# A change to a kernel

A Trainium2 kernel in Tile. Each change is traced through the code before it is run; then its result is given, and at the end why.

## The inputs

From the reference program:

~~~python
D_MODEL = 1024
BATCH = 1
SEQ = 2048
DEPTH = 1
GRID_W = 64
CTX_LEN = 256
HG_DIM = 128
HG_WIDTH = D_MODEL // 2
HG_HEADS = HG_WIDTH // HG_DIM
MLP_WIDTH = D_MODEL - HG_WIDTH
MLP_HEADS = 4
MLP_DIM = MLP_WIDTH // MLP_HEADS
MLP_CHUNK = 128
SCAN_CHUNK = 32
MIX_WIDTH = HG_WIDTH + MLP_WIDTH
PROJ_WIDTH = 5 * HG_WIDTH + 2 * MLP_WIDTH
D_FF = 2816
CONV_W = 3
EPS = 1e-6
kernel_name = "hybrid_hgrn2_gmlp_dit_prefix"
_drawn_inputs = setup_inputs
def setup_inputs(seed: int = 0) -> dict:
    key = jax.random.key(seed)
    ks = jax.random.split(key, 22)
    nrm = jax.random.normal
    L, D, F = DEPTH, D_MODEL, D_FF
    return {
        "x": nrm(ks[0], (BATCH, SEQ, D), jnp.float32),
        "c": nrm(ks[1], (BATCH, D), jnp.float32),
        "ctx": nrm(ks[2], (BATCH, CTX_LEN, D), jnp.float32),
        "c_ctx": nrm(ks[3], (D,), jnp.float32),
        "w_ada": nrm(ks[4], (L, D, 6 * D), jnp.float32) * (0.5 * D ** -0.5),
        "b_ada": nrm(ks[5], (L, 6 * D), jnp.float32) * 0.02,
        "norm_mix": 1.0 + 0.1 * nrm(ks[6], (L, D), jnp.float32),
        "norm_ffn": 1.0 + 0.1 * nrm(ks[7], (L, D), jnp.float32),
        "w_in": nrm(ks[8], (L, D, PROJ_WIDTH), jnp.float32) * D ** -0.5,
        "lb_logits_fwd": nrm(ks[9], (L, HG_WIDTH), jnp.float32),
        "lb_logits_bwd": nrm(ks[10], (L, HG_WIDTH), jnp.float32),
        "hg_norm": 1.0 + 0.1 * nrm(ks[11], (L, HG_WIDTH), jnp.float32),
        "sgu_norm_g": 1.0 + 0.1 * nrm(ks[12], (L, MLP_WIDTH), jnp.float32),
        "sgu_norm_b": 0.02 * nrm(ks[13], (L, MLP_WIDTH), jnp.float32),
        "w_spatial": nrm(ks[14], (L, MLP_HEADS, MLP_CHUNK, MLP_CHUNK), jnp.float32) * MLP_CHUNK ** -0.5,
        "b_spatial": 1.0 + 0.1 * nrm(ks[15], (L, MLP_HEADS, MLP_CHUNK), jnp.float32),
        "w_out": nrm(ks[16], (L, MIX_WIDTH, D), jnp.float32) * MIX_WIDTH ** -0.5,
        "w_up": nrm(ks[17], (L, D, 2 * F), jnp.float32) * D ** -0.5,
        "conv_w": nrm(ks[18], (L, CONV_W, CONV_W, F), jnp.float32) / CONV_W,
        "conv_b": 0.02 * nrm(ks[19], (L, F), jnp.float32),
        "w_down": nrm(ks[20], (L, F, D), jnp.float32) * F ** -0.5,
        "norm_final": 1.0 + 0.1 * nrm(ks[21], (D,), jnp.float32),
    }
def setup_inputs(seed=0):
    import zlib
    import numpy as np
    out = dict(_drawn_inputs(seed))
    spreads = {}
    factors = {'ctx': 200.0,
     'c_ctx': 123.725,
     'hg_norm': 3.737,
     'sgu_norm_g': 3.804,
     'sgu_norm_b': 25.181,
     'b_spatial': 3.641,
     'conv_b': 8.0}
    for name, (base, spread) in spreads.items():
        noise = np.random.default_rng([zlib.crc32(name.encode()), seed]).standard_normal(out[name].shape)
        drawn = base * np.exp(spread * noise) if base else spread * noise
        out[name] = __import__('jax').numpy.asarray(drawn.astype(out[name].dtype))
    for name, factor in factors.items():
        out[name] = (out[name] * factor).astype(out[name].dtype)
    return out
~~~

## The kernel

This version passes the check below. Parts that the changes do not touch are left out, as marked.

~~~python
from contextlib import ExitStack
import numpy as np
import concourse.bass as bass
from concourse import mybir
from concourse.masks import make_identity
from concourse._compat import with_exitstack
F32 = mybir.dt.float32
F32R = mybir.dt.float32r
BF16 = mybir.dt.bfloat16
U8 = mybir.dt.uint8
AF = mybir.ActivationFunctionType
ALU = mybir.AluOpType
PSUM = bass.MemoryType.PSUM
DRAM = bass.MemoryType.DRAM
P = 128
D = 1024
NK = D // P
SEQ = 2048
TH = SEQ // 2
NCH = TH // P
CTX = 256
HW = 512
NH = 4
FF = 2816
NF = FF // P
GW = 64
RH = TH // GW
EPS = 1e-6
LV = [1, 2, 4, 8, 16, 32, 64]
AL = 512
def level_masks():
    i = np.arange(P)
    m = []
    for b in LV:
        same = (i[:, None] // (2 * b)) == (i[None, :] // (2 * b))
        opp = (i[:, None] // b) != (i[None, :] // b)
        m.append(same & opp)
    m.append(np.eye(P, dtype=bool))
    return np.ascontiguousarray(np.stack(m, 1).reshape(P, 8 * P).astype(np.float32))
def view(t, off, dims):
    return bass.AP(t.tensor, t.offset + off, [list(t.ap[0])] + [list(d) for d in dims])
class Tensor:
    def __init__(self, engine):
        self.engine, self.t = engine, 0.0
    def matmul(self, out, lhsT, rhs, **kw):
        n = 1
        for _, count in rhs.ap[1:]:
            n *= count
        self.t += n / 2400 + 0.0135 if rhs.dtype == F32R else 2 * max(0.112, n / 1200 + 0.005)
        return self.engine.matmul(out, lhsT, rhs, **kw)
    def transpose(self, out, in_, identity):
        self.t += 0.109
        return self.engine.transpose(out, in_, identity)
@with_exitstack
def tile_trunk(ctx, tc, x, c, cx, c_ctx, w_ada, b_ada, norm_mix, norm_ffn, w_in, hg_norm, sgu_g, sgu_b,
               w_sp, b_sp, w_out, w_up, conv_w, conv_b, w_down, norm_final, masks, out):
    nc = tc.nc
    V, S, G, T = nc.vector, nc.scalar, nc.gpsimd, Tensor(nc.tensor)
    ld = nc.sync.dma_start
    st = nc.sync.dma_start
    x = x[0]
    w_ada, w_in, w_out, w_up, w_down = w_ada[0], w_in[0], w_out[0], w_up[0], w_down[0]
    cst = ctx.enter_context(tc.tile_pool(name="cst", bufs=1))
    dr = ctx.enter_context(tc.tile_pool(name="dr", bufs=1, space=DRAM))
    ident = cst.tile([P, P], F32, name="ident")
    make_identity(nc, ident)
    ones = cst.tile([P, P], F32, name="ones")
    G.memset(ones, 1.0)
    vec = cst.tile([P, 50], F32, name="vec")
    taps = cst.tile([P, 9 * NF], F32, name="taps")
    mhalf = cst.tile([P, 8], F32, name="mhalf")
    G.memset(mhalf, -0.5)
    nmix, nffn, hgn, sgg, sgb, cvb = (vec[:, 0:8], vec[:, 8:16], vec[:, 16:20], vec[:, 20:24], vec[:, 24:28], vec[:, 28:50])
    a1 = cst.tile([P, 2, 8], F32, name="a1")
    s1 = cst.tile([P, 2, 8], F32, name="s1")
    a2 = cst.tile([P, 8], F32, name="a2")
    s2 = cst.tile([P, 8], F32, name="s2")
    cs2 = cst.tile([P, 8, 2], F32, name="cs2")
    g_d = dr.tile([2, D], F32, name="g_d")
    oT_d = [dr.tile([P, NK, TH], F32, name=f"oT{hh}") for hh in range(2)]
    xh_d = dr.tile([P, NK, TH], F32, name="xh_d")
    xl_d = dr.tile([P, NK, TH], F32, name="xl_d")
    wo_d = dr.tile([P, NK, 2, D], F32, name="wo_d")
    xn_d = [dr.tile([P, D], F32, name=f"xn{i}") for i in range(2 * NCH)]
    def rstd(pool, ss, n, scale, bias=EPS):
        r = pool.tile([P, 8], F32, tag="rs", name="rs")
        G.tensor_scalar(out=r[:, :n], in0=ss, scalar1=scale, scalar2=bias, op0=ALU.mult, op1=ALU.add)
        r2 = pool.tile([P, 8], F32, tag="rs2", name="rs2")
        G.tensor_tensor(out=r2[:, :n], in0=r[:, :n], in1=mhalf[:, :n], op=ALU.pow)
        return r2
    def split(hi, lo, raw, eng=None):
        S.copy(hi, raw)
        (eng or G).tensor_sub(lo, raw, hi.bitcast(F32))
    def mm3(ps, lhi, llo, rhi, rlo, first, last):
        T.matmul(ps, lhi, rhi, start=first, stop=False)
        T.matmul(ps, lhi, rlo, start=False, stop=False)
        T.matmul(ps, llo, rhi, start=False, stop=last)
    class Pump:
        def __init__(self):
            self.tasks, self.soon, self.at = [], [], 0.0
        def add(self, g):
            self.tasks.append(g)
        def later(self, fn, wait):
            self.soon.append((T.t + wait, fn))
        def step(self):
            while self.tasks:
                try:
                    wait = next(self.tasks[0])
                except StopIteration:
                    self.tasks.pop(0)
                    continue
                self.at = T.t + wait
                return
        def slot(self):
            due = [fn for at, fn in self.soon if at <= T.t]
            self.soon = [e for e in self.soon if e[0] > T.t]
            for fn in due:
                fn()
            if self.tasks and T.t >= self.at:
                self.step()
        def drain(self):
            while self.tasks:
                self.step()
        def flush(self):
            while self.soon:
                todo, self.soon = self.soon, []
                for _, fn in todo:
                    fn()
    hg_q, bg_q = Pump(), Pump()
    def slot():
        hg_q.slot()
        bg_q.slot()
    es1, esh, esw = ExitStack(), ExitStack(), ExitStack()
    with es1:
        ps = es1.enter_context(tc.tile_pool(name="ps1", bufs=1, space=PSUM, reuse_waits="tile"))
        p1 = es1.enter_context(tc.tile_pool(name="p1", bufs=1, reuse_waits="tile"))
        pm = es1.enter_context(tc.tile_pool(name="pm", bufs=1, reuse_waits="tile"))
        ph = esh.enter_context(tc.tile_pool(name="ph", bufs=1, side="right", reuse_waits="tile"))
        xh = p1.tile([P, NK, TH], F32R, name="xh", align_bytes=AL)
        xl = p1.tile([P, NK, TH], F32R, name="xl", align_bytes=AL)
        wsT = pm.tile([P, NH, P], F32, name="wsT")
        rh = pm.tile([P, NH, P], F32, name="rh")
        msk = pm.tile([P, 8, P], U8, name="msk")
        hf = [pm.tile([P, P], F32, name=f"hf{h}") for h in range(NH)]
        hb = [pm.tile([P, P], F32, name=f"hb{h}") for h in range(NH)]
        tb0 = [pm.tile([P, NCH], F32, name=f"tb0_{h}") for h in range(NH)]
        def bank(tag):
            return ps.tile([P, 512], F32, tag=tag, name=tag, bufs={"pj": 3, "sc": 2, "mi": 3}[tag])
        def raw_tile():
            return p1.tile([P, D], F32, tag="raw", name="raw", bufs=3)
        w_n = [0]
        def load_w_in(col):
            raw = raw_tile().rearrange("p (k c) -> p k c", c=P)
            ld(raw, w_in[:, col:col + P].rearrange("(k p) c -> p k c", p=P))
            hi = p1.tile([P, NK, P], F32R, tag="whi", name="whi", bufs=2, align_bytes=AL)
            lo = p1.tile([P, NK, P], F32R, tag="wlo", name="wlo", bufs=2, align_bytes=AL)
            w_n[0] += 1
            split(hi, lo, raw, V if w_n[0] < 12 and w_n[0] % 2 else G)
            return hi, lo
        def x_norm(xs, tiles, n):
            ss = pm.tile([P, 8], F32, tag="xss", name="xss", bufs=2)
            for i in range(n):
                jk = pm.tile([P, D], BF16, tag="xjk", name="xjk")
                ld(xs[i], tiles[i])
                S.activation(jk, xs[i], AF.Square, accum_out=ss[:, i:i + 1])
            r = rstd(pm, ss[:, :n], n, 1.0 / D)
            for i in range(n):
                V.tensor_scalar(out=xs[i], in0=xs[i], scalar1=r[:, i:i + 1], scalar2=None, op0=ALU.mult)
        def x_mod(pt, which, k, hi, lo, n, eng):
            fl = pm.tile([P, 512], F32, tag="sig", name="xfl", bufs=2)
            V.tensor_scalar(out=fl[:, :n], in0=pt, scalar1=a1[:, which, k:k + 1], scalar2=s1[:, which, k:k + 1],
                            op0=ALU.mult, op1=ALU.add)
            split(hi, lo, fl[:, :n], eng)
        def rows_of(src, t0, n):
            return [src[(t0 + i) * P:(t0 + i + 1) * P, :] for i in range(n)]
        cc = pm.tile([P, 8, 2], F32, name="cc")
        ld(cc[:, :, 0], c[0].rearrange("(p k) -> p k", k=8))
        ld(cc[:, :, 1], c_ctx.rearrange("(p k) -> p k", k=8))
        sg = pm.tile([P, 8, 2], F32, name="sg")
# ... lines 180 to 184 left out
        def ctx_rows():
            x_norm(xc, rows_of(cx[0], 0, 2), 2)
            for k in range(NK):
                for i in range(2):
                    o = (k % 2) * 256 + i * P
                    T.transpose(pct[k // 2][:, o:o + P], xc[i][:, k * P:(k + 1) * P], ident)
        xg = [ph.tile([P, D], F32, tag=t, name="xg", bufs=2) for t in ("vt", "vt", "sgt", "sgt")]
        for e in range(8):
            wt = ph.tile([P, 8, 256], F32, tag="K" if e % 3 else "Q", name="wt", bufs=2 if e % 3 else 1, align_bytes=AL)
            ld(wt, wv[:, :, e * 256:(e + 1) * 256])
            if e == 0:
                rows = ph.tile([2, 2 * D], F32, tag="F", name="rows", align_bytes=AL)
                ld(rows, b_ada[0:1, :2 * D].broadcast_to([2, 2 * D]))
            if e == 3:
                vr = pm.tile([50, P], F32, tag="gu", name="vr", bufs=2)
# ... lines 200 to 221 left out
        chl = ph.tile([P, NK, CTX], F32R, tag="F", name="ch", align_bytes=AL)
        cll = ph.tile([P, NK, CTX], F32R, tag="Q", name="cl", align_bytes=AL)
# ... lines 224 to 226 left out
        def x_first(g0, xs):
            for k in range(NK):
                pt = bank("mi")
                for i in range(4):
                    T.transpose(pt[:, i * P:(i + 1) * P], xs[i][:, k * P:(k + 1) * P], ident)
                sl = slice(g0 * P, g0 * P + 512)
                x_mod(pt, 0, k, xh[:, k, sl], xl[:, k, sl], 512, V if k % 2 else G)
                if k % 2:
                    yield 1.6
        done = set()
        def x_start():
            xk = [ph.tile([P, 2, D], F32, tag="K", name="xk", bufs=2, align_bytes=AL) for i in range(2)]
            xs = [xk[i // 2][:, i % 2, :] for i in range(4)]
            yield from x_first(0, xg)
            done.add("x0a")
            x_norm(xs, rows_of(x, 4, 4), 4)
            yield 2.0
            yield from x_first(4, xs)
        def x_second():
            xk = ph.tile([P, 2, D], F32, tag="K", name="xk2", bufs=2, align_bytes=AL)
            sp = ph.tile([P, 4, 512], F32R, tag="K", name="sp", bufs=2, align_bytes=AL)
# ... lines 248 to 265 left out
        def misc():
            for l in range(0, 8, 4):
                mf = pm.tile([P, 4, P], F32, tag="gu", name="mf", bufs=2)
# ... lines 269 to 271 left out
            wsr = pm.tile([P, NH, P], F32, tag="nt", name="wsr", bufs=2)
            ld(wsr, w_sp[0].rearrange("h p q -> p h q"))
            bsb = pm.tile([P, NH, P], F32, tag="nt", name="bsb", bufs=2)
# ... lines 275 to 289 left out
            for i in range(2):
                tr = pm.tile([99, P], F32, tag="nt", name="tr", bufs=2)
# ... lines 292 to 296 left out
        def level_update(arr, W, B, tot, kk):
            n = W // (2 * B)
            nb = W // B
            o = view(arr, 0, [[2 * B, n], [W + B, 2], [1, B]])
            if kk:
                t = view(tot, nb + 1, [[2, n], [-(nb + 1), 2], [0, B]])
            else:
                t = view(tot, 1, [[2, n], [nb - 1, 2], [0, B]])
            V.tensor_mul(o, o, t)
        def next_tot(tot, W, B):
            nb = W // B
            od = B in (1, 4, 16, 64)
            t2 = ph.tile([P, 2 * (W // (2 if od else 4))], F32, tag=f"T{int(od)}", name="tot")
            t2 = t2[:, :nb].rearrange("p (d n) -> p d n", d=2)
            V.tensor_mul(t2, tot[:, :, 0::2], tot[:, :, 1::2])
            return t2
        def run_banks(banks, peek=None):
            keys = [(b[0], b[2]) for b in banks]
            cols = list(dict.fromkeys(keys))
# ... lines 316 to 318 left out
            for i, (col, n0, n, sink, pre) in enumerate(banks):
# ... lines 320 to 336 left out
                if keys[i] not in keys[i + 1:]:
                    nxt.pop(keys[i])
        def tile_banks(col, sink, W=TH, pre=None):
            return [(col, n0, min(512, W), sink, pre if n0 == 0 else None) for n0 in range(0, W, 512)]
        def sink_gate(F, K, d_t, d_k):
            def f(n0, n, pj):
                S.activation(F[:, d_t, n0:n0 + n], pj, AF.Sigmoid)
                S.activation(K[:, d_k, n0:n0 + n], pj, AF.Sigmoid, scale=-1.0)
            return f
        def sink_gate_x(F, K, d_t, d_k):
            def f(n0, n, pj):
                S.activation(F[:, d_t, n0:n0 + n], pj, AF.Sigmoid)
                if d_k == 0:
                    o = view(K, n0, [[2, n // 2], [TH + 1, 2]])
                else:
                    o = view(K, n0 + TH, [[2, n // 2], [1 - TH, 2]])
                S.activation(o, pj.rearrange("p (m h) -> p m h", h=2), AF.Sigmoid, scale=-1.0)
            return f
        def level_keys(K, B, tot):
            W, nb = TH, TH // B
            K2 = ph.tile([P, 2, W], F32, tag="K", name="K2", bufs=2, align_bytes=AL)
# ... lines 358 to 374 left out
        def sink_v(vt):
            def f(n0, n, pj):
                vc = pm.tile([P, 512], F32, tag="vv", name="vv", bufs=2)
                S.copy(vc[:, :n], pj)
                def g():
                    pt = bank("mi")
                    for i in range(n // P):
                        T.transpose(pt[:, i * P:(i + 1) * P], vc[:, i * P:(i + 1) * P], ident)
                    S.copy(vt[:, n0:n0 + n], pt[:, :n])
                hg_q.later(g, 2.2)
            return f
        def ctx_state(h, F, K, vt):
# ... lines 387 to 396 left out
            kt = ph.tile([P, 512], F32, tag="on", name="ckt", bufs=2)
# ... lines 398 to 404 left out
            for d, dst in ((0, hf[h]), (1, hb[h])):
                a, b = (0, 1) if d == 0 else (1, 0)
                t = ph.tile([P, P], F32, tag="cdh", name="cdh", bufs=2)
# ... lines 408 to 411 left out
        def need(q, what):
            while what not in done:
                assert q.tasks
                q.step()
        def marked(g, what):
            yield from g
            done.add(what)
        cS = ph.tile([P, 4, CTX], F32, tag="S", name="cS")
        cf = ph.tile([P, NCH + 1, P], F32, tag="fs", name="cf")
        cb = ph.tile([P, NCH + 1, P], F32, tag="bst", name="cb")
# ... lines 422 to 429 left out
            def pre(h=h):
                if h >= 2:
                    need(hg_q, ("ctx", h - 2))
                if h:
                    F, K, vt = sets[(h - 1) % 2]
                    hg_q.add(marked(ctx_state(h - 1, F, K, vt), ("ctx", h - 1)))
# ... lines 436 to 439 left out
        def ctx_last():
            hg_q.add(marked(ctx_state(NH - 1, *sets[1]), ("ctx", NH - 1)))
        qb_d = [dr.tile([P, TH], F32, name=f"qb{h}") for h in range(NH)]
        op_d = [dr.tile([P, TH], F32, name=f"op{h}") for h in range(NH)]
        dh_d = [dr.tile([P, TH], F32, name=f"dh{h}") for h in range(NH)]
        sg_d = [dr.tile([P, TH], F32, name=f"sg{h}") for h in range(NH)]
        def sgu(hh, h):
            z = {}
            def su(n0, n, pj):
                gu = pm.tile([P, 512], F32, tag="gu", name="gu", bufs=2)
                S.activation(gu, pj, AF.Gelu)
                while n0 not in z:
                    hg_q.flush()
                zt = z.pop(n0)
                G.tensor_mul(zt, zt, gu)
                st(oT_d[hh][:, 4 + h, n0:n0 + n], zt)
            def sv(n0, n, pj):
                gv = pm.tile([P, 512], F32, tag="vv", name="gv", bufs=2)
                S.activation(gv, pj, AF.Gelu)
                def ln():
# ... lines 460 to 462 left out
                    bs = pm.tile([P, 4, 6], F32, tag="bs", name="bs", bufs=2)
                    mv = pm.tile([P, 4, 2], F32, tag="mv", name="mv", bufs=2)
# ... lines 465 to 468 left out
                    nt = pm.tile([P, 512], F32, tag="nt", name="nt", bufs=2)
# ... lines 470 to 472 left out
                    def mix():
                        pz = bank("mi")
                        for i in range(4):
                            T.matmul(pz[:, i * P:(i + 1) * P], nt[:, i * P:(i + 1) * P], wsT[:, h, :],
                                     start=True, stop=True)
                        V.scalar_tensor_tensor(out=nt.rearrange("p (c q) -> p c q", q=P),
                                               in0=pz.rearrange("p (c q) -> p c q", q=P), scalar=sgg[:, h:h + 1],
                                               in1=view(rh, h * P, [[0, 4], [1, P]]), op0=ALU.mult, op1=ALU.add)
                        z[n0] = nt
# ... lines 482 to 484 left out
        def o_norm(o):
            ss = ph.tile([P, 4], F32, tag="oss", name="oss", bufs=2)
            for i in range(4):
                jk = ph.tile([P, P], BF16, tag="ojk", name="ojk", bufs=2)
                S.activation(jk, o[:, i * P:(i + 1) * P], AF.Square, accum_out=ss[:, i:i + 1])
            r = rstd(ph, ss, 4, 1.0 / P)
            on = ph.tile([P, 512], F32, tag="on", name="on", bufs=2)
            V.tensor_mul(on.rearrange("p (c q) -> p c q", q=P), o.rearrange("p (c q) -> p c q", q=P),
                         view(r, 0, [[1, 4], [0, P]]))
            return on
        def o_gate(hh, h, g0, on, sg):
            pt = bank("mi")
            for i in range(4):
                T.transpose(pt[:, i * P:(i + 1) * P], on[:, i * P:(i + 1) * P], ident)
            ot = pm.tile([P, 512], F32, tag="ot", name="ot", bufs=2)
            V.scalar_tensor_tensor(out=ot, in0=pt, scalar=hgn[:, h:h + 1], in1=sg[:, g0:g0 + 512],
                                   op0=ALU.mult, op1=ALU.mult)
            st(oT_d[hh][:, h, g0:g0 + 512], ot)
# ... lines 503 to 515 left out
        def hg(hh, h, F, K, qs, vt, sgt):
            kd = ph.tile([P, TH], F32, tag="T1", name="kd")
            G.tensor_add(kd, K[:, 0, :], K[:, 1, :])
            Q = ph.tile([P, 2, TH], F32, tag="Q", name="Q", align_bytes=AL)
# ... lines 520 to 522 left out
            sc = ph.tile([P, NCH, P], F32, tag="S", name="sc")
# ... lines 524 to 532 left out
            for l, B in enumerate(LV):
# ... lines 534 to 546 left out
                K = level_keys(K, B, tot)
                tot = next_tot(tot, TH, B)
                yield 4.2
            kt = ph.tile([P, 2, TH], F32, tag="K", name="kt", bufs=2, align_bytes=AL)
# ... lines 551 to 559 left out
            fs = ph.tile([P, NCH + 1, P], F32, tag="fs", name="fs")
            bs_ = ph.tile([P, NCH + 1, P], F32, tag="bst", name="bs_")
# ... lines 562 to 579 left out
            for g in range(0, NCH, 4):
# ... lines 581 to 591 left out
                else:
                    ot = pm.tile([P, 512], F32, tag="ot", name="op", bufs=2)
# ... lines 594 to 601 left out
        def deferred(h):
            t = ph.tile([P, 2, TH], F32, tag="Q", name="Qb", align_bytes=AL)
            Qb, sgt = t[:, 0, :], t[:, 1, :]
            op = ph.tile([P, TH], F32, tag="S", name="op")
            bs_ = ph.tile([P, NCH + 1, P], F32, tag="bst", name="bs2")
# ... lines 607 to 627 left out
        def ada_block(e):
            col = 2 * D + e * 512
            acc = pm.tile([P, 512], F32, tag="acc", name="acc")
# ... lines 631 to 642 left out
            if e in (0, 1, 6, 7):
                T.matmul(pa[:1, :], ones[:, :1], acc, start=True, stop=True)
                gr = pm.tile([P, 512], F32, tag="ot", name="gr", bufs=2)
# ... lines 646 to 656 left out
        def w_out_ops():
            for k in range(NK):
                for n in range(2):
# ... lines 660 to 665 left out
                    hi = pm.tile([P, 512], F32, tag="acc", name="wo_hi")
# ... lines 667 to 671 left out
        def silu(dst, scale):
            def f(n0, n, pj):
                t = pm.tile([P, 512], F32, tag="sig", name="sig", bufs=2)
                S.activation(t, pj, AF.Sigmoid)
                V.scalar_tensor_tensor(out=dst[:, n0:n0 + n], in0=pj, scalar=scale, in1=t, op0=ALU.mult, op1=ALU.mult)
            return f
        def head(hh, h):
# ... lines 679 to 681 left out
            def pre_v():
                if before[0] >= 0:
                    need(hg_q, (before[0], before[1], "end"))
                t["sgt"] = ph.tile([P, TH], F32, tag="sgt", name="sgt", bufs=2)
                t["vt"] = ph.tile([P, TH], F32, tag="vt", name="vt", bufs=2)
            def pre_q():
                if prev[0] >= 0:
                    need(hg_q, (prev[0], prev[1], "diag"))
                t["qs"] = ph.tile([P, TH], F32, tag="qs", name="qs")
            def pre_g():
                if prev[0] >= 0:
                    need(hg_q, (prev[0], prev[1], "keys"))
                else:
                    need(bg_q, "x1")
                    for e in range(8):
                        bg_q.add(ada_block(e))
                    bg_q.add(w_out_ops())
                t["F"] = ph.tile([P, 2, TH], F32, tag="F", name="F", align_bytes=AL)
                t["K"] = ph.tile([P, 2, TH], F32, tag="K", name="K", bufs=2, align_bytes=AL)
            def post():
                hg_q.add(marked(hg(hh, h, t["F"], t["K"], t["qs"], t["vt"], t["sgt"]), (hh, h, "end")))
                if hh == 1:
                    hg_q.add(deferred(h))
# ... lines 705 to 710 left out
        def sgu_banks(hh, h):
            t = {}
            def pre():
                need(bg_q, "misc")
                t["s"] = sgu(hh, h)
            cu, cv = 5 * HW + h * P, 6 * HW + h * P
            return tile_banks(cv, lambda: t["s"][1], TH, pre) + tile_banks(cu, lambda: t["s"][0])
        def with_post(banks, post):
            col, n0, n, sink, pre = banks[0]
            def both():
                post()
                if pre is not None:
                    pre()
            return [(col, n0, n, sink, both)] + banks[1:]
# ... lines 725 to 728 left out
        seq = []
# ... lines 730 to 737 left out
        def sgu_part(hh, h, which):
            if (hh, h) not in half_s:
                half_s[hh, h] = sgu_banks(hh, h)
            return half_s[hh, h][:2] if which == "v" else half_s[hh, h][2:]
# ... lines 742 to 753 left out
        for q in range(0, TH, 512):
            for k in range(0, NK, 2):
                ld(xh[:, k:k + 2, q:q + 512].bitcast(F32), xh_d[:, k:k + 2, q:q + 512])
                ld(xl[:, k:k + 2, q:q + 512].bitcast(F32), xl_d[:, k:k + 2, q:q + 512])
        seq = []
        for item in "f0 b0 f1 v0 b1 f2 u0 b2 f3 b3 v1 u1 v2 u2 v3 u3".split():
            h = int(item[1])
            if item[0] == "f":
                front, back, head_post = head(1, h)
                part = front
            else:
                part = back if item[0] == "b" else sgu_part(1, h, item[0])
            seq += with_post(part, post)
            post = head_post if item[0] == "b" else lambda: None
        wo, pw_box = {}, []
        def open_wo():
            hg_q.drain()
            bg_q.drain()
            esh.close()
            pw = esw.enter_context(tc.tile_pool(name="pw", bufs=1, side="right", reuse_waits="tile"))
            pw_box.append(pw)
            wo["h"] = pw.tile([P, NK, D], F32R, name="woh", align_bytes=AL)
            wo["l"] = pw.tile([P, NK, D], F32R, name="wol", align_bytes=AL)
            wo["o"] = lambda: pw.tile([P, 2, NK, P], F32R, tag="o", name="o", align_bytes=AL)
            def load():
                for k in range(NK):
                    ld(wo["h"][:, k, :].bitcast(F32), wo_d[:, k, 0, :])
                    ld(wo["l"][:, k, :].bitcast(F32), wo_d[:, k, 1, :])
                    yield 4.0
                raw = raw_tile().rearrange("p (k c) -> p k c", c=P)
                ld(raw, oT_d[0][:, :, 0:P])
                yield 3.0
                wo["o0"] = wo["o"]()
                split(wo["o0"][:, 0], wo["o0"][:, 1], raw, V)
                yield 0.0
            bg_q.add(load())
            bg_q.rate = 1.0
        i = len(seq) - 6
        pre0 = seq[i][4]
        def wo_hook():
            if pre0 is not None:
                pre0()
            open_wo()
        seq[i] = (*seq[i][:4], wo_hook)
        run_banks(seq)
        bg_q.drain()
        hg_q.flush()
    esx, esp = ExitStack(), ExitStack()
    px = esx.enter_context(tc.tile_pool(name="px", bufs=1, reuse_waits="tile"))
    ps2 = esp.enter_context(tc.tile_pool(name="ps2", bufs=1, space=PSUM, reuse_waits="tile"))
    NR = 4
    xah = px.tile([P, NR, 4, 512], F32R, name="xah", align_bytes=AL)
    xal = px.tile([P, NR - 1, 4, 512], F32R, name="xal", align_bytes=AL)
    def ubank():
        return ps2.tile([P, 512], F32, tag="up", name="up", bufs=4)
    def dbank():
        return ps2.tile([P, 2, 512], F32, tag="dn", name="dn", bufs=2)
    def a_tiles():
        return tuple(px.tile([P, 4, P], F32R, tag=w, name=w, bufs=4, align_bytes=AL) for w in ("Ah", "Al"))
    def v_tile():
        return px.tile([P, TH + GW], F32, tag="cv", name="cv", bufs=3)
    def c_tile():
        return px.tile([P, NK, P], F32R, tag="fl", name="fl", bufs=2, align_bytes=AL)
    def raw_tile2():
        return px.tile([P, 4, 2 * P], F32, tag="raw", name="raw", bufs=4)
    class Unit:
        def __init__(self, hh, kind, p):
            self.hh, self.kind, self.f = hh, kind, 2 * p
            self.raw, self.A, self.s1 = [], {}, None
        def load_half(self, k):
            col = self.f * P + (FF if self.kind == "g" else 0)
            raw = raw_tile2()
            ld(raw, w_up[k * 512:(k + 1) * 512, col:col + 2 * P].rearrange("(k p) c -> p k c", p=P))
            self.raw.append(raw)
        def load(self):
            for k in range(2):
                self.load_half(k)
        def prep(self, i):
            a11, a21 = self.raw[0][:, :, :P], self.raw[0][:, :, P:]
            a12, a22 = self.raw[1][:, :, :P], self.raw[1][:, :, P:]
            self.A[i] = a_tiles()
            if i == 1:
                self.s1 = c_tile()[:, :4, :].bitcast(F32)
                G.tensor_add(self.s1, a21, a22)
                G.tensor_sub(a21, a11, a21)
                G.tensor_sub(a11, self.s1, a11)
            hi, lo = self.A[i]
            src = (a11, a12, a11, self.s1, a21, a12, a22)[i]
            split(hi, lo, src)
            if i == 1:
                G.tensor_sub(a12, a12, a11)
    units = []
    for hh in range(2):
        order = [("g", 0), ("g", 1)]
        for p in range(2, NF // 2):
            order += [("g", p), ("a", p - 2)]
        order += [("a", NF // 2 - 2), ("a", NF // 2 - 1)]
        units += [Unit(hh, *o) for o in order]
    prods = []
    first = [(0, 1, 2, 4, 8, 10, 12), (3, 5, 6, 7, 9, 11, 13)]
    for n, u in enumerate(units):
        at = first[n] if n < 2 else [14 * (n // 2) + 2 * i + 3 * (n % 2) for i in range(7)]
        prods += [(at[i], u, i) for i in range(7)]
    prods = [(u, i) for _, u, i in sorted(prods, key=lambda t: t[0])]
    LOOK = 3
# ... lines 859 to 863 left out
    yd = [dr.tile([P, 2, 7, 4, 512], F32, name=f"yd{hh}") for hh in range(2)]
    def prep(n):
        if n < len(prods):
            prods[n][0].prep(prods[n][1])
            for u in raw_at.get(n, ()):
                u.load()
    with tc.tile_pool(name="po", bufs=1, reuse_waits="tile") as po:
        def second_norm(hh, g0, xs, ss, bank_):
# ... lines 872 to 876 left out
            for k in range(4):
# ... lines 878 to 891 left out
                hi = px.tile([P, 7, P], F32R, tag="yst", name="yst", bufs=2, align_bytes=AL)
# ... lines 893 to 902 left out
        tiles = [(0, g) for g in range(NCH)] + [(1, g) for g in range(NCH)]
        def fetch_o(t):
            hh, g = tiles[t]
            raw = raw_tile2().rearrange("p a b -> p (a b)").rearrange("p (k c) -> p k c", c=P)
            ld(raw, oT_d[hh][:, :, g * P:(g + 1) * P])
            return raw
        def split_o(t, raw):
            o = po.tile([P, 2, NK, P], F32R, tag="o", name="o", align_bytes=AL) if t % 2 else wo["o"]()
            split(o[:, 0], o[:, 1], raw, V)
            return o
        def fetch_x(t):
            xt = raw_tile2()
            ld(xt.rearrange("p a b -> p (a b)"), x[t * P:(t + 1) * P, :])
            return xt.rearrange("p a b -> p (a b)")
        nt_ = len(tiles)
        raw_o = {1: fetch_o(1)}
        xts = {0: fetch_x(0)}
        ops = {0: wo["o0"]}
        xs = []
        for t, (hh, g) in enumerate(tiles):
            if g % 2 == 0:
                ss = px.tile([P, 2], F32, tag="ss", name="ss", bufs=2)
# ... lines 925 to 957 left out
    gs_d = [dr.tile([P, 2, GW], F32, name=f"gs{f}") for f in range(NF)]
    as_d = [dr.tile([P, GW], F32, name=f"as{f}") for f in range(NF)]
    m_d = [dr.tile([P, SEQ], F32, name=f"m{f}") for f in range(NF)]
    pf = esx.enter_context(tc.tile_pool(name="pf", bufs=1, reuse_waits="tile"))
    B = [[xah[:, i] if i < NR else None, xal[:, i] if i < NR - 1 else None] for i in range(7)]
    far = [(i, w) for i in range(7) for w in range(2) if B[i][w] is None]
    for i, w in far:
        B[i][w] = pf.tile([P, 4, 512], F32R, name=f"y{'hl'[w]}{i}", align_bytes=AL if (i, w) == far[0] else None)
    def load_b(hh, i, w):
        ld(B[i][w].bitcast(F32), yd[hh][:, w, i])
    for i, w in far:
        load_b(0, i, w)
    RW = GW + 2
    gp = [pf.tile([P, RH + 2, RW], F32, name=f"gp{i}") for i in range(4)]
    for i in range(2):
        G.memset(gp[i], 0.0)
    def g_rows(hh, f, n2):
        return view(gp[f % 4], (1 + 2 * n2) * RW + 1, [[4 * RW, 4], [RW, 2], [1, GW]])
    def v_cols(hh, f, n2):
        return view(vals[hh, f], hh * GW + n2 * P, [[2 * P, 4], [1, P]])
    vals, work, tapped = {}, [], set()
    out_v = [0]
    def edge(hh, f):
        e = edges[:, f % 4]
        if hh:
            ld(e[:, 0, :], gs_d[f][:, 1, :])
            ld(e[:, 1, :], as_d[f])
        return e
    def conv(hh, f, e):
        gt = gp[f % 4]
        cp = dbank().rearrange("p a b -> p (a b)")
        cr = cp.rearrange("p (r c) -> p r c", c=GW)
        S.activation(cr, gt[:, 0:RH, 0:GW], AF.Identity, bias=cvb[:, f:f + 1], scale=taps[:, f:f + 1])
        yield
        for t in range(1, 9):
            V.scalar_tensor_tensor(out=cr, in0=gt[:, t // 3:t // 3 + RH, t % 3:t % 3 + GW],
                                   scalar=taps[:, t * NF + f:t * NF + f + 1], in1=cr, op0=ALU.mult, op1=ALU.add)
            yield
        if hh:
            for t in range(6, 9):
                V.scalar_tensor_tensor(out=e[:, 0, :], in0=gt[:, 1, t % 3:t % 3 + GW],
                                       scalar=taps[:, t * NF + f:t * NF + f + 1], in1=e[:, 0, :],
                                       op0=ALU.mult, op1=ALU.add)
        tapped.add((hh, f))
        while out_v[0] == 3:
            yield "full"
        out_v[0] += 1
        vt = v_tile()
        if hh == 0:
            S.activation(vt[:, :TH - GW], cp[:, :TH - GW], AF.Gelu)
            S.copy(e[:, 0, :], cp[:, TH - GW:])
            S.dma_start(gs_d[f][:, 1, :], e[:, 0, :])
            G.memset(vt[:, TH - GW:TH], 1.0)
        else:
            S.activation(vt[:, GW:], cp, AF.Gelu)
            S.activation(e[:, 0, :], e[:, 0, :], AF.Gelu)
            G.tensor_mul(vt[:, :GW], e[:, 0, :], e[:, 1, :])
        vals[hh, f] = vt
        yield
    def conv_step():
        while work:
            for w in work[:2]:
                try:
                    if next(w) != "full":
                        return True
                except StopIteration:
                    work.remove(w)
                    break
            else:
                return False
        return False
    def need(which, key):
        while key not in which:
            assert conv_step()
    def put_m(hh, f):
        vt = vals[hh, f]
        if hh == 0:
            st(m_d[f][:, :TH - GW], vt[:, :TH - GW])
            st(as_d[f], vt[:, TH - GW:TH])
        else:
            st(m_d[f][:, TH - GW:], vt)
        out_v[0] -= 1
    def quad(p, kind):
        return p.rearrange("p (j c) -> p j c", c=P) if kind == "a" else p.rearrange("p (j r c) -> p j r c", r=2, c=GW)
    def after(u, i, p):
        hh, f, kind = u.hh, u.f, u.kind
        if i == 0:
            t = pf.tile([P, 2 * 512], F32, tag="keep", name="keep", bufs=2)
# ... lines 1046 to 1054 left out
        c, n2, add = {1: (0, 0, u.u), 4: (1, 1, u.u3), 5: (0, 1, u.u3), 6: (1, 0, u.u)}[i]
# ... lines 1056 to 1059 left out
        else:
# ... lines 1061 to 1067 left out
            else:
                V.tensor_add(add, p, add)
                G.tensor_mul(o, quad(add, kind), o)
                put_m(hh, f + c)
        if kind == "g" and i == 4:
            V.tensor_add(u.u, p, u.u)
        if kind == "g" and i == 6:
            for ff in (f, f + 1):
                if hh == 0:
                    st(gs_d[ff][:, 0, :], gp[ff % 4][:, RH, 1:GW + 1])
                else:
                    ld(gp[ff % 4][:, 0, 1:GW + 1], gs_d[ff][:, 0, :])
                work.append(conv(hh, ff, edge(hh, ff)))
    last_use = {}
    for n, (u, i) in enumerate(prods):
        if u.hh == 0:
            last_use[i] = n
    for n, (u, i) in enumerate(prods):
        p = ubank()
        hi, lo = u.A[i]
        for k in range(4):
            mm3(p, hi[:, k, :], lo[:, k, :], B[i][0][:, k, :], B[i][1][:, k, :], k == 0, k == 3)
            bg_q.slot()
        if n == 6:
            bg_q.drain()
        if n == 7:
            edges = px.tile([P, 7, P], F32R, tag="yst", name="edges", bufs=2, align_bytes=AL).bitcast(F32)
# ... lines 1095 to 1103 left out
        conv_step() and conv_step()
    while conv_step():
        pass
    esx.close()
    esp.close()
    with tc.tile_pool(name="pd", bufs=1, reuse_waits="tile") as pd_, \
            tc.tile_pool(name="ps3", bufs=1, space=PSUM, reuse_waits="tile") as ps3:
        wd = [tuple(pd_.tile([P, D], F32R, name=f"w{w}{f}") for w in "hl") for f in range(NF)]
        g2b = pd_.tile([P, D], F32, name="g2b")
        nfb = pd_.tile([P, D], F32, name="nfb")
        ms = {}
        todo = [(tg, f) for tg in range(4) for f in range(NF)]
        def fetch_m():
            if not todo:
                return
            tg, f = todo.pop(0)
            if tg == 0:
                raw = pd_.tile([P, D], F32, tag="xt", name="raw", bufs=3)
                ld(raw, w_down[f * P:(f + 1) * P, :])
                split(*wd[f], raw, V)
            mh = pd_.tile([P, 512], F32R, tag="mh", name="mh", bufs=2)
            ml = pd_.tile([P, 512], F32R, tag="ml", name="ml", bufs=2)
            raw = pd_.tile([P, D], F32, tag="xt", name="raw", bufs=3)[:, :512]
            ld(raw, m_d[f][:, tg * 512:(tg + 1) * 512])
            split(mh, ml, raw, V)
            ms[tg, f] = mh, ml
        def finish(ti, pd):
            xt = pd_.tile([P, D], F32, tag="xt", name="xt", bufs=3)
            ld(xt, xn_d[ti])
            pd = pd.rearrange("p a b -> p (a b)")
            V.tensor_mul(pd, pd, g2b)
            V.tensor_add(xt, pd, xt)
            ss = pd_.tile([P, 1], F32, tag="ss", name="ss", bufs=2)
            S.activation(pd, xt, AF.Square, accum_out=ss)
            r = rstd(pd_, ss, 1, 1.0 / D)
            V.scalar_tensor_tensor(out=xt, in0=xt, scalar=r[:, 0:1], in1=nfb, op0=ALU.mult, op1=ALU.mult)
            st(out[ti * P:(ti + 1) * P, :], xt)
        fetch_m()
        ld(g2b, g_d[1:2, :].broadcast_to([P, D]))
        ld(nfb, norm_final.rearrange("(o d) -> o d", o=1).broadcast_to([P, D]))
        for tg in range(4):
            pds = [ps3.tile([P, 2, 512], F32, tag="dn", name="dn", bufs=4) for i in range(4)]
            def down(i, f):
                m, w = ms[tg, f], wd[f]
                for n in range(2):
                    mm3(pds[i][:, n, :], m[0][:, i * P:(i + 1) * P], m[1][:, i * P:(i + 1) * P],
                        w[0][:, n * 512:(n + 1) * 512], w[1][:, n * 512:(n + 1) * 512], f == 0, f == NF - 1)
            for f in range(NF - 2):
                fetch_m()
                for i in range(4):
                    down(i, f)
            fetch_m()
            for i in range(4):
                for f in range(NF - 2, NF):
                    down(i, f)
                finish(tg * 4 + i, pds[i])
            fetch_m()
_INS = ["x", "c", "ctx", "c_ctx", "w_ada", "b_ada", "norm_mix", "norm_ffn", "w_in", "hg_norm", "sgu_norm_g", "sgu_norm_b",
        "w_spatial", "b_spatial", "w_out", "w_up", "conv_w", "conv_b", "w_down", "norm_final"]
def kernel(**inputs):
    import concourse.bacc as _bacc
    import concourse.tile as _tile
    from concourse.bass_utils import run_bass_kernel_spmd as _run
    nc = _bacc.Bacc("TRN2", target_bir_lowering=False, num_devices=1)
    arrays = {f"in_{n}_dram": np.ascontiguousarray(inputs[n]) for n in _INS}
    arrays["in_masks_dram"] = level_masks()
    args = [nc.dram_tensor(n, a.shape, mybir.dt.from_np(a.dtype), kind="ExternalInput").ap() for n, a in arrays.items()]
    out = nc.dram_tensor("out_0_dram", (1, SEQ, D), F32, kind="ExternalOutput").ap()
    with _tile.TileContext(nc) as tc:
        tile_trunk(tc, *args, out[0])
    r = _run(nc, [arrays], core_ids=[0])
    return r.results[0]["out_0_dram"]
~~~

## The check

Each version is built for the chip and then run in the instruction-level simulator with its race detector on. The run must end, and the outputs must be finite and agree with the reference within bounds. A version can fail by a data race, a semaphore race, a deadlock, NaN or inf, wrong values, a read of memory that it has not written, or a refusal by the build. The simulator fills memory that was never written with NaN and refuses most reads of bytes that still belong to an earlier tile. Tile gives a tile its slot at its first write; tiles of one tag take their slots in the order in which the code first writes them, while other ready work may be reordered; a deadlock over slots is found when the kernel is built. The race detector takes semaphore waits and drains, with what follows from them, as order. Queue order serves between TensorE's matmuls and transposes, except in the row-tile case below; on another engine it does not order a compute instruction's write after an earlier compute instruction's read, whatever the distance. It also counts as data races, when nothing orders them, two engines on one PSUM bank and 32-partition quadrant, reads included; two matmuls from different row tiles of one tiling mode into one bank and quadrant; and two Pool instructions in which different Q7 cores both read or both write the same 16 partitions, the cores being counted from each operand's start partition. A wait on an engine's compute instruction covers its earlier compute instructions. Most reads of SBUF or PSUM bytes last written under another tensor's name are refused, padding included.

## Change 1, to the kernel above

~~~diff
--- before.py
+++ after.py
@@ -82,11 +82,12 @@
     xl_d = dr.tile([P, NK, TH], F32, name="xl_d")
     wo_d = dr.tile([P, NK, 2, D], F32, name="wo_d")
     xn_d = [dr.tile([P, D], F32, name=f"xn{i}") for i in range(2 * NCH)]
-    def rstd(pool, ss, n, scale, bias=EPS):
+    def rstd(pool, ss, n, scale, bias=EPS, eng=None):
         r = pool.tile([P, 8], F32, tag="rs", name="rs")
-        G.tensor_scalar(out=r[:, :n], in0=ss, scalar1=scale, scalar2=bias, op0=ALU.mult, op1=ALU.add)
+        e = eng or G
+        e.tensor_scalar(out=r[:, :n], in0=ss, scalar1=scale, scalar2=bias, op0=ALU.mult, op1=ALU.add)
         r2 = pool.tile([P, 8], F32, tag="rs2", name="rs2")
-        G.tensor_tensor(out=r2[:, :n], in0=r[:, :n], in1=mhalf[:, :n], op=ALU.pow)
+        e.tensor_tensor(out=r2[:, :n], in0=r[:, :n], in1=mhalf[:, :n], op=ALU.pow)
         return r2
     def split(hi, lo, raw, eng=None):
         S.copy(hi, raw)
@@ -799,11 +800,12 @@
         bg_q.drain()
         hg_q.flush()
     esx, esp = ExitStack(), ExitStack()
+    pb = ctx.enter_context(tc.tile_pool(name="pb", bufs=1, reuse_waits="tile"))
     px = esx.enter_context(tc.tile_pool(name="px", bufs=1, reuse_waits="tile"))
     ps2 = esp.enter_context(tc.tile_pool(name="ps2", bufs=1, space=PSUM, reuse_waits="tile"))
     NR = 4
-    xah = px.tile([P, NR, 4, 512], F32R, name="xah", align_bytes=AL)
-    xal = px.tile([P, NR - 1, 4, 512], F32R, name="xal", align_bytes=AL)
+    xah = pb.tile([P, NR, 4, 512], F32R, tag="xah", name="xah", align_bytes=AL)
+    xal = pb.tile([P, NR - 1, 4, 512], F32R, tag="xal", name="xal", align_bytes=AL)
     def ubank():
         return ps2.tile([P, 512], F32, tag="up", name="up", bufs=4)
     def dbank():
@@ -1078,10 +1080,41 @@
                 else:
                     ld(gp[ff % 4][:, 0, 1:GW + 1], gs_d[ff][:, 0, :])
                 work.append(conv(hh, ff, edge(hh, ff)))
+    wd, ms, raws, g2 = {}, {}, {}, []
+    NX = NR + NR - 1
+    def wd_tile(f):
+        if f in (0, NR):
+            tag, n = ("xah", NR) if f == 0 else ("xal", NR - 1)
+            t = pb.tile([P, n, 2, D], F32R, tag=tag, name="wd_" + tag, align_bytes=AL)
+            for i in range(n):
+                wd[f + i] = t[:, i, 0, :], t[:, i, 1, :]
+        elif f >= NX:
+            wd[f] = tuple(pd_.tile([P, D], F32R, name=f"w{w}{f}") for w in "hl")
+        return wd[f]
+    def load_w(f, raw):
+        ld(raw, w_down[f * P:(f + 1) * P, :])
+        raws["w", f] = raw
+    def load_m(tg, f, raw):
+        ld(raw, m_d[f][:, tg * 512:(tg + 1) * 512])
+        raws[tg, f] = raw
+    def cast_w(f):
+        raw = raws.pop(("w", f))
+        V.tensor_mul(raw, raw, g2[0])
+        split(*wd_tile(f), raw, V)
+    def cast_m(tg, f, hi, lo):
+        split(hi, lo, raws.pop((tg, f)), V)
+        ms[tg, f] = hi, lo
+    def down(pds, i, tg, f, halves=(0, 1)):
+        m, w = ms[tg, f], wd[f]
+        for n in halves:
+            mm3(pds[i][:, n, :], m[0][:, i * P:(i + 1) * P], m[1][:, i * P:(i + 1) * P],
+                w[0][:, n * 512:(n + 1) * 512], w[1][:, n * 512:(n + 1) * 512], f == 0, f == NF - 1)
     last_use = {}
     for n, (u, i) in enumerate(prods):
         if u.hh == 0:
             last_use[i] = n
+    NP = len(prods)
+    assert max(n for n, (u, i) in enumerate(prods) if i < NR) == NP - 6
     for n, (u, i) in enumerate(prods):
         p = ubank()
         hi, lo = u.A[i]
@@ -1101,63 +1134,117 @@
             for w in range(2):
                 load_b(1, i, w)
         prep(n + LOOK)
+        if n == NP - 5:
+            g2.append(c_tile().rearrange("p a b -> p (a b)").bitcast(F32))
+            ld(g2[0], g_d[1:2, :].broadcast_to([P, D]))
+            for f in range(2):
+                load_w(f, raw_tile2().rearrange("p a b -> p (a b)"))
+                load_m(0, f, raw_tile2()[:, 0:2, :].rearrange("p a b -> p (a b)"))
+        if n in (NP - 3, NP - 2):
+            cast_w(n - NP + 3)
+            cast_m(0, n - NP + 3, *(t.rearrange("p a b -> p (a b)") for t in a_tiles()))
         conv_step() and conv_step()
     while conv_step():
         pass
+    esp.close()
+    ps3 = ctx.enter_context(tc.tile_pool(name="ps3", bufs=1, space=PSUM, reuse_waits="tile"))
+    def groups():
+        return [ps3.tile([P, 2, 512], F32, tag="dn", name="dn", bufs=4) for i in range(4)]
+    pds = groups()
+    for f in range(2):
+        for i in range(4):
+            down(pds, i, 0, f)
     esx.close()
-    esp.close()
-    with tc.tile_pool(name="pd", bufs=1, reuse_waits="tile") as pd_, \
-            tc.tile_pool(name="ps3", bufs=1, space=PSUM, reuse_waits="tile") as ps3:
-        wd = [tuple(pd_.tile([P, D], F32R, name=f"w{w}{f}") for w in "hl") for f in range(NF)]
-        g2b = pd_.tile([P, D], F32, name="g2b")
-        nfb = pd_.tile([P, D], F32, name="nfb")
-        ms = {}
-        todo = [(tg, f) for tg in range(4) for f in range(NF)]
-        def fetch_m():
-            if not todo:
-                return
-            tg, f = todo.pop(0)
+    pd_ = ctx.enter_context(tc.tile_pool(name="pd", bufs=1, reuse_waits="tile"))
+    def row_tile():
+        return pd_.tile([P, D], F32, tag="xt", name="xt", bufs=3)
+    def vec_tile(src):
+        t = pd_.tile([P, D], F32, tag="vb", name="vb")
+        ld(t, src.broadcast_to([P, D]))
+        return t
+    seq = [(tg, f) for tg in range(4) for f in range(NF)]
+    def load(n):
+        if n < len(seq):
+            tg, f = seq[n]
             if tg == 0:
-                raw = pd_.tile([P, D], F32, tag="xt", name="raw", bufs=3)
-                ld(raw, w_down[f * P:(f + 1) * P, :])
-                split(*wd[f], raw, V)
-            mh = pd_.tile([P, 512], F32R, tag="mh", name="mh", bufs=2)
-            ml = pd_.tile([P, 512], F32R, tag="ml", name="ml", bufs=2)
-            raw = pd_.tile([P, D], F32, tag="xt", name="raw", bufs=3)[:, :512]
-            ld(raw, m_d[f][:, tg * 512:(tg + 1) * 512])
-            split(mh, ml, raw, V)
-            ms[tg, f] = mh, ml
-        def finish(ti, pd):
-            xt = pd_.tile([P, D], F32, tag="xt", name="xt", bufs=3)
-            ld(xt, xn_d[ti])
-            pd = pd.rearrange("p a b -> p (a b)")
-            V.tensor_mul(pd, pd, g2b)
-            V.tensor_add(xt, pd, xt)
-            ss = pd_.tile([P, 1], F32, tag="ss", name="ss", bufs=2)
-            S.activation(pd, xt, AF.Square, accum_out=ss)
-            r = rstd(pd_, ss, 1, 1.0 / D)
-            V.scalar_tensor_tensor(out=xt, in0=xt, scalar=r[:, 0:1], in1=nfb, op0=ALU.mult, op1=ALU.mult)
-            st(out[ti * P:(ti + 1) * P, :], xt)
-        fetch_m()
-        ld(g2b, g_d[1:2, :].broadcast_to([P, D]))
-        ld(nfb, norm_final.rearrange("(o d) -> o d", o=1).broadcast_to([P, D]))
-        for tg in range(4):
-            pds = [ps3.tile([P, 2, 512], F32, tag="dn", name="dn", bufs=4) for i in range(4)]
-            def down(i, f):
-                m, w = ms[tg, f], wd[f]
-                for n in range(2):
-                    mm3(pds[i][:, n, :], m[0][:, i * P:(i + 1) * P], m[1][:, i * P:(i + 1) * P],
-                        w[0][:, n * 512:(n + 1) * 512], w[1][:, n * 512:(n + 1) * 512], f == 0, f == NF - 1)
-            for f in range(NF - 2):
-                fetch_m()
-                for i in range(4):
-                    down(i, f)
-            fetch_m()
+                load_w(f, row_tile())
+            load_m(tg, f, pd_.tile([P, 512], F32, tag="mr", name="mr", bufs=2))
+    def cast(n):
+        if n < len(seq):
+            tg, f = seq[n]
+            if tg == 0:
+                cast_w(f)
+            cast_m(tg, f, *(pd_.tile([P, 512], F32R, tag=t, name=t, bufs=2) for t in ("mh", "ml")))
+    xts = {}
+    def residual(ti, halves=None):
+        xts[ti] = halves or [row_tile()]
+        w = D // len(xts[ti])
+        for j, t in enumerate(xts[ti]):
+            ld(t, xn_d[ti][:, j * w:j * w + w])
+    def finish(ti, pd):
+        xt = xts.pop(ti)
+        ss = pd_.tile([P, 2], F32, tag="ss", name="ss", bufs=3)
+        w = D // len(xt)
+        pd = pd.rearrange("p a b -> p (a b)")
+        for j, t in enumerate(xt):
+            sl = slice(j * w, j * w + w)
+            V.tensor_add(t, pd[:, sl], t)
+            S.activation(pd[:, sl], t, AF.Square, accum_out=ss[:, j:j + 1])
+        yield
+        if len(xt) > 1:
+            V.tensor_add(ss[:, 0:1], ss[:, 0:1], ss[:, 1:2])
+        r = rstd(pd_, ss[:, 0:1], 1, 1.0 / D, eng=V)
+        for j, t in enumerate(xt):
+            sl = slice(j * w, j * w + w)
+            V.scalar_tensor_tensor(out=t, in0=t, scalar=r[:, 0:1], in1=g2[0][:, sl], op0=ALU.mult, op1=ALU.mult)
+            st(out[ti * P:(ti + 1) * P, sl], t)
+        yield
+    g2[0] = vec_tile(g_d[1:2, :])
+    load(2)
+    load(3)
+    cast(2)
+    fin = []
+    for n in range(2, len(seq)):
+        tg, f = seq[n]
+        if f == NF - 3:
+            for i in range(3):
+                residual(tg * 4 + i)
+        if f == NF - 1 and tg == 3:
+            residual(15, [pd_.tile([P, 512], F32, tag="mr", name="mr", bufs=2) for i in range(2)])
+        load(n + 2)
+        if tg and f < 2:
+            if f == 0:
+                pds = groups()
+                cast(n + 1)
+                for g in fin:
+                    next(g)
+                fin = []
+            else:
+                for ff, tiles_ in ((0, (0, 1, 2)), (1, (0, 1, 2)), (0, (3,)), (1, (3,))):
+                    for i in tiles_:
+                        down(pds, i, tg, ff)
+                cast(n + 1)
+            continue
+        cast(n + 1)
+        if f < NF - 1:
             for i in range(4):
-                for f in range(NF - 2, NF):
-                    down(i, f)
-                finish(tg * 4 + i, pds[i])
-            fetch_m()
+                down(pds, i, tg, f)
+            continue
+        if tg == 0:
+            g2[0] = vec_tile(norm_final.rearrange("(o d) -> o d", o=1))
+        for i in range(4):
+            last = tg == 3 and i == 3
+            for h in ((0,), (1,)) if last else ((0, 1),):
+                down(pds, i, tg, f, h)
+            if i == 3 and not last:
+                residual(tg * 4 + 3)
+            g = finish(tg * 4 + i, pds[i])
+            next(g)
+            for o in fin:
+                next(o)
+            fin = [g]
+    for g in fin:
+        next(g)
 _INS = ["x", "c", "ctx", "c_ctx", "w_ada", "b_ada", "norm_mix", "norm_ffn", "w_in", "hg_norm", "sgu_norm_g", "sgu_norm_b",
         "w_spatial", "b_spatial", "w_out", "w_up", "conv_w", "conv_b", "w_down", "norm_final"]
 def kernel(**inputs):
~~~

### Trace

**Step 1, the hunks in order.**
- `rstd` gains `eng`; tags `rs`/`rs2` are unchanged.
- Pool `pb` opens before `px`. `xah`/`xal` move into it under tags `xah` and `xal`, one slot each.
- New helpers: `wd_tile`, `load_w`, `load_m`, `cast_w` (multiplies by `g2[0]`), `cast_m`, `down`. `NP` and an assert are added.
- At `n == NP - 5`: `g2` goes in an `fl` tile, and four `raw` tiles are loaded. At `NP-3` and `NP-2`: casts into `xah` and `Ah`/`Al`.
- `esp` closes first, then `ps3` opens, with 16 `mm3` calls for f = 0, 1. Then `esx` closes and `pd_` opens.
- The tail is rewritten: tags `xt` (3 bufs), `vb` (1), `mr` (2), `mh`/`ml` (2), `ss` (3). It runs `load(n+2)`, `cast(n+1)`, residual prefetch, and generator `finish`.

**Step 2, `rstd` on V.** `tensor_scalar` and `tensor_tensor` take [P,1] F32 SBUF operands, all legal for VectorE. `mhalf` is written by `G.memset` at the start.

**Step 3, the assert.** NF = 22, so each half has 2 + 18 + 2 = 22 units; 44 units and NP = 308. The last pair has positions 14k+2i (even unit) and 14k+3+2i (odd unit). From the end: odd i=6, odd i=5, even i=6, odd i=4, even i=5, odd i=3. The last i < 4 is NP-6, so the assert holds.

**Step 4, reuse of `xah`.** Can `wd[0]` overwrite operands still being read? Old: 4·4·512·4 = 32768 bytes. New: 4·2·1024·4 = 32768 bytes. `xal`: 3·4·512 = 3·2·1024 = 6144 words. The first new write is `S.copy(hi, raw)` at NP-3, traced after the last reader at NP-6. The shared tag makes it wait for the release, so this closes.

**Step 5, the early `raw` tiles.** Order: w0, m0, w1, m1 against four bufs that hold the raws of units 42 and 43. The m1 tile needs unit 43's second raw, whose last read is `prep(NP-1)`, called at n = NP-4, after this load in the code. Is that a cycle? That prep needs an `Ah` slot freed by product NP-5, and its own raw; neither comes from m1. The load only waits. `Ah`/`Al` for `cast_m(0,0)` take the pair of product NP-4, which is already multiplied. No cycle here.

**Step 6, contents.** `load_m(0, 0)` reads columns 0:512 of `m_d[0]`, stored by `put_m` with `hh == 0` as `[:TH - GW]` = 0:960, earlier. `g_d` is produced in left-out lines of `ada_block`; `bg_q.drain()` in `open_wo` precedes this read. Scaling column d of `w_down` by g2[d] equals scaling the product's column d, so `finish` may drop its multiplication.

**Step 7, PSUM.** `ps2` used 4 + 2·2 = 8 banks. `ps3` uses 4·2 = 8 after `esp.close()`. Each bank has one group, started only at `f == 0`, and the reordered f = 0, 1 for tg > 0 still issues f = 0 first in each bank. TensorE matmuls complete in order by the Trainium skill's TensorE page.

**Step 8, space in the tail.** `pb` 57344; 15 pairs of `w` at 8192 = 122880; `vb` 4096; `xt` 12288; `mr` 4096; `mh`/`ml` 8192: total 208896. `ss` 96, `rs`/`rs2` 64. The printed `cst` tiles, padded to 32: 512+512+224+800+32+64+64+32+32+64 = 2336. Alignment of `pb` to 512 adds 224. The sum is 211616, against 224−16, about 208 KiB, in the skill's SBUF page. It fits, as far as printed tiles show.

**Step 9, `mr` and `mh`.** First trips: `load(2)`, `load(3)`, `cast(2)`; then n = 2: `load(4)`, `cast(3)`, `down` f = 2. `load(4)` takes mr of 2, cast already. `mh` holds two entries. At tg ≥ 1, f = 0 the downs are deferred, and at f = 1 both run before `cast(n + 1)`, so two slots serve.

**Step 10, `xt`, three slots.** For tg = 0, `load` calls `load_w(f, row_tile())`. Middle trip, n = 10: w12 is loaded, w11 is cast; two or three tiles live, each released by its cast. This closes for ordinary trips.

Do the residuals fit beside them? Trip n = 19 is (0, 19), and `NF - 3` = 19, so:
- `for i in range(3): residual(tg * 4 + i)` writes r0, r1, r2 through `row_tile()`.
- Then `load(n + 2)` = `load(21)`. seq[21] = (0, 21), tg is 0, so `load_w(21, row_tile())` takes another `xt`.

Order of first writes on the tag: ..., w19, w20, r0, r1, r2, w21. w19 was cast at n = 18. r0 and r1 take free slots; r2 takes w20's after `cast(20)` later in this trip. All three slots are then r0, r1, r2, and w21 needs one of them released.

**Step 11, who releases r0?** Its last accessors are in `finish(0, pds[0])`: `V.tensor_add(t, pd[:, sl], t)`, the scaling, and `st(out...)`. They are traced at n = 21 after `down(pds, 0, 0, 21)`. The add reads `pds[0]` behind the f = 21 matmuls. Those read `wd[21]`, written by `cast_w(21)`, which reads raw w21. r1 and r2 similarly need `pds[1]` and `pds[2]` with f = 21.

So w21's load waits for r0, r0 for `finish(0)`, `finish(0)` for the f = 21 matmuls, and these for w21. Could w21 be written before r0? Tiles of one tag are first written in code order, and r0 to r2 come first. The replaced code loaded `xt` in `finish`, after every weight load of the tag, so it had no such ring.

**Step 12, remaining places.** For tg ≥ 1 no weight uses `xt`: three residuals fit, and the fourth follows `finish` of the first ones. At tg = 3, `residual(15, ...)` takes two `mr` tiles after the last casts have freed them or will, and no later load exists. `vb` changes at n = 21 after `cast_w(21)` at n = 20. These add no fault.

**Step 13, weighing.** The only fault found is the slot cycle on `xt` at tg = 0, f = 19, independent of timing. It should surface when the kernel is scheduled at build, before any value or race can be judged. The forecast is a deadlock over slots.

Verdict before the run: it deadlocks (chance of passing: 4 in 100).

### Result

The version deadlocked.

~~~text
DeadlockException: Deadlock detected!
Tile vb_17803 (needed by I-17804, InstDMACopy from kernel.py::1163) is waiting for a slot of tag 'vb' (without tag= or offset=, a tile's tag is its name) of pool 'pd' (bufs=1); all of that tag's slots are held by vb_17080.
Tile xt_17725 (needed by I-17726, InstDMACopy from kernel.py::1095) is waiting for a slot of tag 'xt' (without tag= or offset=, a tile's tag is its name) of pool 'pd' (bufs=3); all of that tag's slots are held by xt_17719, xt_17721, xt_17723.
Tile mh_17867 (needed by I-17869, InstTensorCopy from kernel.py::93) is waiting for a slot of tag 'mh' (without tag= or offset=, a tile's tag is its name) of pool 'pd' (bufs=2); all of that tag's slots are held by mh_17769, mh_17799.
Tile dn_17863 (needed by I-17879, InstMatmult from kernel.py::50) is waiting for a slot of tag 'dn' (without tag= or offset=, a tile's tag is its name) of pool 'ps3' (bufs=4); all of that tag's slots are held by dn_17023, dn_17024, dn_17025, dn_17026.
Tile mr_17877 (needed by I-17878, InstDMACopy from kernel.py::1098) is waiting for a slot of tag 'mr' (without tag= or offset=, a tile's tag is its name) of pool 'pd' (bufs=2); all of that tag's slots are held by mr_17797, mr_17861.
If the tiles on a line above must be live at the same time, raise bufs= for their tag or give some of them another tag.
  line 1259, in kernel: with _tile.TileContext(nc) as tc:
~~~

## Trying a fix

Steps 10 and 11 found it. In the message, `xt_17725` is raw w21, whose load waits; `xt_17719`, `xt_17721` and `xt_17723` are r0 to r2, holding all three slots. The waits on `vb`, `mh`, `dn` and `mr` follow from this ring.

~~~diff
--- before.py
+++ after.py
@@ -1207,4 +1207,5 @@
     for n in range(2, len(seq)):
         tg, f = seq[n]
+        load(n + 2)
         if f == NF - 3:
             for i in range(3):
@@ -1212,5 +1213,4 @@
         if f == NF - 1 and tg == 3:
             residual(15, [pd_.tile([P, 512], F32, tag="mr", name="mr", bufs=2) for i in range(2)])
-        load(n + 2)
         if tg and f < 2:
             if f == 0:
~~~

The order on `xt` becomes w19, w20, w21, r0, r1, r2. The residuals then wait only for `cast_w(19)`, `cast_w(20)` and `cast_w(21)`, none of which needs a residual; r3 waits for `finish(0)`. No slot or byte is added. What remains is risk the deadlock hid: races or values in the new tail. Passing is likely. Chance of passing: 88 in 100.

The patched version was refused by the build.

~~~text
DOES NOT COMPILE: (TensorTensor: I-17826)Source Kernel "kernel:"File "kernel.py",line 90 [INTERNAL_ERROR] [NCC_IBIR766] Instruction I-17826 (TensorTensor) cannot run on engine DVE: TensorTensor 'pow' is only supported on the Pool engine; it has no datapath on engine [DVE] and produces an out-of-bounds NEFF. This is an instruction-specific engine requirement. Please check if the opcode is allowed to run on this engine with this exact instruction configuration.
[cut]
~~~

### A second try, on top of the first

The first fault is gone: the build passed the slot allocation, and another fault that the deadlock hid now shows. The message says that I-17826, a TensorTensor from line 90, cannot run on DVE, because TensorTensor `pow` is supported only on the Pool engine. Line 90 is `e.tensor_tensor(..., op=ALU.pow)` in `rstd`. The change replaced `G` there by `e = eng or G`, and the new `finish` passes `eng=V`, so the power goes to VectorE. Step 2 called that legal after looking only at shapes, dtype and memory. No other printed call passes `eng`. The repair tried here puts the power back on GpSimd; the multiply and add of `tensor_scalar` may stay on `e`. Doing it in `rstd` covers any caller.

~~~diff
--- before.py
+++ after.py
@@ -88,5 +88,5 @@
         e.tensor_scalar(out=r[:, :n], in0=ss, scalar1=scale, scalar2=bias, op0=ALU.mult, op1=ALU.add)
         r2 = pool.tile([P, 8], F32, tag="rs2", name="rs2")
-        e.tensor_tensor(out=r2[:, :n], in0=r[:, :n], in1=mhalf[:, :n], op=ALU.pow)
+        G.tensor_tensor(out=r2[:, :n], in0=r[:, :n], in1=mhalf[:, :n], op=ALU.pow)
         return r2
     def split(hi, lo, raw, eng=None):
~~~

Every power is then the Pool instruction of the passing kernel, on SBUF tiles that all start at partition 0. Tile orders VectorE's `tensor_scalar`, the power and the final scaling through `r` and `r2`. No tile or slot is added, so no new ring over slots arises. The remaining risk is a second refusal, or a race or wrong value in the rewritten tail, which has not been simulated yet; the slot orders recounted there all close. Chance of passing: 88 in 100.

The patched version passed the check.

The pass confirms both repairs together: no ring over slots, no refusal, no race or wrong value, though not run on a chip. The patch cures both faults for the check. It gives up `pow` on VectorE and puts w21 ahead of the residuals on `xt`. The first edit alone was refused; the second was not run without the first. "No other printed call passes `eng`" holds only for `rstd`: `split(hi, lo, fl[:, :n], eng)` passes one. No further place to mend shows.

## Why change 1 failed

Two rules decide the case. By the check's statement, tiles of one tag are first written in code order, so a prefetch that fills a tag must not be released by work that needs a later tile of it.

By the build's refusal, TensorTensor `pow` runs on the Pool engine only. Before the change `rstd` issued it on `G` for every caller. That fault lay behind the ring, since the instruction check came only after the order was found.

On a chip. The build stops while the instructions are being ordered, so no program exists and nothing reaches a chip.

The trace in hindsight. The forecast was right, and by the real cause. Step 11 decided it, on the first-write order set out in step 10. Step 2 is shown false by the first try: legal shapes, dtype and memory do not make `pow` legal on VectorE. The deadlock came first and hid this in the run; step 13 counted one fault where there were two.

Recounted and holding: NP = 308, the `ps2` and `ps3` totals of 8 banks each, the cast of w20 on trip 19, and the tail space of 211616 bytes against about 208 KiB as far as printed tiles show. Step 12 cleared `vb` in code order, and that holds: the patched version keeps the same `vb` change.

The pass also settles for the checker the doubts on `xah` reuse, the early `raw` tiles and the space. Step 6 rests partly on left-out `ada_block` lines, and step 8 on the printed `cst` tiles only.

To carry over. When a prefetch is moved ahead of the last load on a shared tag, list the first writes of that tag in code order and count slots. If the prefetched tiles fill the tag and are released only by work that needs a later load on it, the build finds a ring. When an instruction moves to another engine, check that the new engine runs the operation itself, as well as the operands. A first fault can hide a later refusal.
